# A change to a kernel

A Trainium2 kernel in Tile for eight cores. Each change is traced through the code before it is run; then its result is given, and at the end why.

## The inputs

From the reference program:

~~~python
D_MODEL = 1024
BATCH = 1
SEQ = 1024
DEPTH = 1
N_MIXERS = 2
N_HYENA_LAYERS = (DEPTH + N_MIXERS - 1) // N_MIXERS
N_NA_LAYERS = DEPTH // N_MIXERS
GRID_W = 64
RMS_EPS = 1e-6
HY_SHORT_CONV = 3
HY_EMB_DIM = 33
HY_N_BANDS = (HY_EMB_DIM - 1) // 2
HY_FILTER_WIDTH = 64
HY_FAST_DECAY_PCT = 0.3
HY_SLOW_DECAY_PCT = 1.5
HY_DECAY_TARGET = 1e-2
NA_HEADS = 16
NA_HEAD_DIM = D_MODEL // NA_HEADS
NA_KH = 8
NA_KW = 16
FFN_HIDDEN = -(-8 * D_MODEL // (3 * 256)) * 256
kernel_name = "hybrid_hyena_natten_encoder"
_drawn_inputs = setup_float32
def setup_float32(seed: int = 0) -> dict:
    key = jax.random.key(0)
    ks = iter(jax.random.split(key, 40))
    nrm = lambda shape, scale: scale * jax.random.normal(next(ks), shape, jnp.float32)
    D, F, NH, NN = D_MODEL, FFN_HIDDEN, N_HYENA_LAYERS, N_NA_LAYERS
    base_decay = jnp.abs(jnp.linspace(math.log(HY_DECAY_TARGET) / HY_SLOW_DECAY_PCT,
                                      math.log(HY_DECAY_TARGET) / HY_FAST_DECAY_PCT, D, dtype=jnp.float32))
    return {
        "x": nrm((BATCH, SEQ, D), 1.0),
        "norm_mix": 1.0 + nrm((DEPTH, D), 0.02),
        "norm_ffn": 1.0 + nrm((DEPTH, D), 0.02),
        "norm_final": 1.0 + nrm((D,), 0.02),
        "hy_w_in": nrm((NH, D, 3 * D), D ** -0.5),
        "hy_b_in": nrm((NH, 3 * D), 0.02),
        "hy_conv_w": nrm((NH, HY_SHORT_CONV, 3 * D), HY_SHORT_CONV ** -0.5),
        "hy_conv_b": nrm((NH, 3 * D), 0.02),
        "hy_f_w1": nrm((NH, HY_EMB_DIM, HY_FILTER_WIDTH), HY_EMB_DIM ** -0.5),
        "hy_f_b1": nrm((NH, HY_FILTER_WIDTH), 0.02),
        "hy_f_w2": nrm((NH, HY_FILTER_WIDTH, HY_FILTER_WIDTH), HY_FILTER_WIDTH ** -0.5),
        "hy_f_b2": nrm((NH, HY_FILTER_WIDTH), 0.02),
        "hy_f_w3": nrm((NH, HY_FILTER_WIDTH, HY_FILTER_WIDTH), HY_FILTER_WIDTH ** -0.5),
        "hy_f_b3": nrm((NH, HY_FILTER_WIDTH), 0.02),
        "hy_f_freq": 1.0 + nrm((NH, HY_FILTER_WIDTH), 0.02),
        "hy_f_wout": nrm((NH, HY_FILTER_WIDTH, 2 * D), HY_FILTER_WIDTH ** -0.5),
        "hy_decay": base_decay * (1.0 + nrm((NH, 2, D), 0.05)),
        "hy_skip": nrm((NH, D), 0.5),
        "hy_w_out": nrm((NH, D, D), D ** -0.5),
        "hy_b_out": nrm((NH, D), 0.02),
        "na_w_qkv": nrm((NN, D, 3 * D), D ** -0.5),
        "na_b_qkv": nrm((NN, 3 * D), 0.02),
        "na_rpb": nrm((NN, NA_HEADS, 2 * NA_KH - 1, 2 * NA_KW - 1), 0.02),
        "na_w_o": nrm((NN, D, D), D ** -0.5),
        "na_b_o": nrm((NN, D), 0.02),
        "ffn_w_gate": nrm((DEPTH, D, F), D ** -0.5),
        "ffn_w_up": nrm((DEPTH, D, F), D ** -0.5),
        "ffn_w_down": nrm((DEPTH, F, D), F ** -0.5),
    }
def setup_float32(seed=0):
    import zlib
    import numpy as np
    out = dict(_drawn_inputs(seed))
    spreads = {}
    factors = {'norm_mix': 3.148,
     'norm_ffn': 12.898,
     'norm_final': 8.961,
     'hy_b_in': 3.52,
     'hy_conv_b': 3.364,
     'hy_f_b1': 8.0,
     'hy_f_b2': 8.0,
     'hy_f_b3': 8.0,
     'hy_f_freq': 8.0,
     'hy_decay': 3.354,
     'hy_b_out': 22.552}
    for name, (base, spread) in spreads.items():
        noise = np.random.default_rng([zlib.crc32(name.encode()), seed]).standard_normal(out[name].shape)
        drawn = base * np.exp(spread * noise) if base else spread * noise
        out[name] = __import__('jax').numpy.asarray(drawn.astype(out[name].dtype))
    for name, factor in factors.items():
        out[name] = (out[name] * factor).astype(out[name].dtype)
    return out
def setup_inputs():
    return {k: jnp.asarray(v).astype(jnp.bfloat16) for k, v in setup_float32(0).items()}
~~~

## The kernel

This version passes the check below.

~~~python
import numpy as np
import ml_dtypes
from concourse import mybir
import concourse.bass as bass
from concourse.replica_groups import get_cc_xor_peer_info
BF = mybir.dt.bfloat16
F32 = mybir.dt.float32
ACT = mybir.ActivationFunctionType
ALU = mybir.AluOpType
EPS = 1e-6
ALL = [list(range(8))]
TWO_PI = 6.283185
MAGIC = 12582912.0
C8 = ("core_a", "core_b", "hbm")
NF = 4
SETS = ((0, 64), (64, 128))
def input_shard_spec():
    return {
        "hy_decay": (None, None, C8),
        "hy_skip": (None, C8),
        "ffn_w_gate": (None, None, "hbm"),
        "ffn_w_up": (None, None, "hbm"),
        "ffn_w_down": (None, "hbm", None),
    }
def _consts():
    bf = ml_dtypes.bfloat16
    n = np.arange(512)[:, None].astype(np.float64)
    j = np.arange(512)[None, :].astype(np.float64)
    th = np.pi * (2 * n + 1) * (4 * j + 1) / 4096.0
    mp = np.cos(th) + np.sin(th)
    mm = np.cos(th) - np.sin(th)
    perm = np.concatenate([np.arange(0, 512, 2), np.arange(1, 512, 2)])
    th1 = np.pi * (perm[:, None] + 1.0) * (4 * j + 1) / 2048.0
    cc, ss = np.cos(th1), np.sin(th1)
    def chunk(m):
        return m.reshape(4, 128, 512).transpose(1, 0, 2)
    fwd = np.stack([chunk(mp), chunk(mm)], axis=1)
    filt = np.stack([chunk(cc), chunk(ss)], axis=1)
    inv = np.stack([chunk(mp.T), chunk(mm.T)], axis=1)
    pos = np.concatenate([perm + 1, 1023 - perm])
    pos[1023] = 0
    L = 1024
    t = np.linspace(0.0, 1.0, L, dtype=np.float32).astype(np.float64)
    w = 2.0 * np.pi * np.arange(L) / L
    bands = np.linspace(1e-4, 15, 16)
    feat = np.concatenate([t[:, None], np.cos(bands[None] * w[:, None]), -np.sin(bands[None] * w[:, None])], axis=1)
    feat = feat[pos].T
    c0 = np.zeros((128, 592), np.float32)
    c0[0:33, 0:512] = feat[:, 0:512]
    c0[64:97, 0:512] = feat[:, 512:1024]
    c16 = c0[:, 512:528]
    c16[:, 0:8] = -t[pos].reshape(8, 128).T
    p = np.arange(128)
    c16[:, 8] = np.where(p % 2 == 0, 1.0, -1.0)
    c16[:, 9] = -c16[:, 8]
    c16[:, 10] = -0.5
    c0[:, 528:592] = np.eye(128).astype(bf).view(np.float32)
    return dict(
        fwd=np.ascontiguousarray(fwd).astype(bf),
        filt=np.ascontiguousarray(filt).astype(bf),
        inv=np.ascontiguousarray(inv).astype(bf),
        c0=c0,
    )
def kernel(tc, ins, outs):
    nc = tc.nc
    K = _consts()
    dr = {k: nc.inline_tensor(v, name="cst_" + k) for k, v in K.items()}
    out = outs[0]
    class Ordered:
        def __init__(self, eng):
            self.eng = eng
        def __getattr__(self, name):
            f = getattr(self.eng, name)
            return lambda *a, **k: tc.keep_in_program_order(f(*a, **k))
    vec, act, pool, pe = Ordered(nc.vector), Ordered(nc.scalar), Ordered(nc.gpsimd), Ordered(nc.tensor)
    sb = tc.alloc_tile_pool(name="sb", bufs=1)
    tmp = tc.alloc_tile_pool(name="tmp", bufs=2)
    psA = tc.alloc_tile_pool(name="psA", bufs=4, space=bass.MemoryType.PSUM)
    psB = tc.alloc_tile_pool(name="psB", bufs=4, space=bass.MemoryType.PSUM)
    turn = [0]
    def bank(name, shape=(128, 512), dt=F32, pool=None):
        if pool is None:
            turn[0] += 1
            pool = (psA, psB)[turn[0] % 2]
        return pool.tile(list(shape), dt, tag="b", name=name)
    def bankB(name, shape=(128, 512), dt=F32):
        return bank(name, shape, dt, psB)
    share = {
        "y1": "hh", "x1T": "hh", "xr": "ha", "h2X": "E", "aT": "win", "prr": "sq0", "prs": "sq1", "PQ": "muk", "GR": "hm01",
        "x2T": "hm01", "of": "muk", "x2g": "R1", "sq3": "R2", "x1g": "v", "sqT": "sq2", "sq3t": "s", "sq4": "v", "sq5": "x0g", "sq6": "R1", "sq7": "R2",
        "wd0": "filt", "wd1": "fwd", "oall0": "xT0", "oall1": "xT1",
    }
    def T(shape, dt, name):
        return sb.tile(list(shape), dt, name=name, tag=share.get(name, name))
    def after(inst, *deps):
        for d in deps:
            tc.add_manual_dep(inst.ins, d.ins.name, mybir.DependencyInfo(mybir.DependencyClass.Sync, mybir.DependencyReason.DATA), reason="hold")
    def load(out_, in_, *deps):
        d = nc.sync.dma_start(out=out_, in_=in_)
        tc.keep_in_program_order(d)
        after(d, *deps)
        return d
    mm, tr = pe.matmul, pe.transpose
    act.preload_act_table(ACT.Exp)
    dec = T([128, 2, 128], BF, "dec")
    act.dma_start(out=dec[:], in_=ins["hy_decay"][0:1].broadcast_to([128, 2, 128]))
    c16 = T([128, 16], F32, "c16")
    act.dma_start(out=c16[:], in_=dr["c0"][:, 512:528])
    c0 = T([128, 592], F32, "c0")
    act.dma_start(out=c0[:], in_=dr["c0"][:, :])
    w1d = T([112, 64], BF, "w1d")
    vec.memset(w1d[:], 0.0)
    for h in range(2):
        act.dma_start(out=w1d[64 * h:64 * h + 33, :], in_=ins["hy_f_w1"][0])
    rowsM = T([4, 128], BF, "rowsM")
    rowsG = T([8, 128], BF, "rowsG")
    load(rowsG[:], ins["norm_mix"].rearrange("o (c p) -> (o c) p", p=128))
    load(rowsM[3:4, :].rearrange("p (h c) -> p h c", h=2), ins["hy_f_b3"][0:1, :].unsqueeze(1).broadcast_to([1, 2, 64]))
    pid = nc.sync.partition_id()
    ch = bass.ds(pid * 128, 128)
    win = T([128, 8, 3, 128], BF, "win")
    wv = ins["hy_w_in"][0].rearrange("(k p) (g c) -> p k g c", p=128, g=3)
    xT = [T([128, 4, 1024], BF, "xT%d" % i) for i in range(2)]
    xv = ins["x"][0]
    xc = lambda c: xT[c // 4][:, c % 4, :]
    def loadx(i):
        tc.keep_in_program_order(nc.sync.dma_start_transpose(out=xT[i // 2][:, 2 * (i % 2):2 * (i % 2) + 2, :], in_=xv[:, 256 * i:256 * i + 256]))
    load(win[:, :, 2, :], wv[:, :, 2, ch])
    loadx(0)
    loadx(1)
    load(win[:, :, 1, :], wv[:, :, 1, ch])
    loadx(2)
    loadx(3)
    load(win[:, :, 0, :], wv[:, :, 0, ch])
    feat = c0[0:112, 0:512]
    ident = c0[:, 528:592].bitcast(BF)
    sgE = c16[:, 8:9]
    sgO = c16[:, 9:10]
    neg_half = c16[:, 10:11]
    w2d = T([128, 64], BF, "w2d")
    w3d = T([128, 64], BF, "w3d")
    rowsB = T([16, 128], BF, "rowsB")
    rowsL = T([24, 128], BF, "rowsL")
    wout2 = T([128, 2, 128], BF, "wout2")
    warm = T([128, 512], BF, "warm")
    vec.memset(warm[:], 1.0)
    def busy(n):
        pb = bank("pb")
        for _ in range(n):
            mm(pb[:], lhsT=warm[:, 0:128], rhs=warm[:], start=True, stop=True)
    def rowm(i, k):
        pool.dma_start(out=rowsM[i:i + 1, :].rearrange("p (h c) -> p h c", h=2), in_=ins[k][0:1, :].unsqueeze(1).broadcast_to([1, 2, 64]))
    for i, k in enumerate(("hy_f_freq", "hy_f_b1", "hy_f_b2")):
        rowm(i, k)
    for wd_, k in ((w2d, "hy_f_w2"), (w3d, "hy_f_w3")):
        for h in range(2):
            pool.dma_start(out=wd_[64 * h:64 * h + 64, :], in_=ins[k][0])
    mask2 = T([128, 128], BF, "mask2")
    vec.memset(mask2[:], 0.0)
    vec.memset(mask2[0:64, 0:64], 1.0)
    vec.memset(mask2[64:128, 64:128], 1.0)
    ones = T([128, 1], BF, "ones")
    vec.memset(ones[:], 1.0)
    zero8 = T([128, 8], BF, "zero8")
    vec.memset(zero8[:], 0.0)
    busy(9)
    dabs = T([128, 256], F32, "dabs")
    dec2 = dec[:].rearrange("p a b -> p (a b)")
    vec.scalar_tensor_tensor(out=dabs[:], in0=dec2, scalar=-1.0, in1=dec2, op0=ALU.mult, op1=ALU.max)
    E = T([128, 8, 256], BF, "E")
    for c in range(8):
        act.activation(out=E[:, c], in_=dabs[:], func=ACT.Exp, scale=c16[:, c:c + 1])
    act.preload_act_table(ACT.Silu)
    sq = [T([128, 1024], BF, "sq3t" if c == 3 else "sq%d" % c) for c in range(8)]
    def square(c):
        if c in (6,):
            vec.tensor_tensor(out=sq[c][:], in0=xc(c), in1=xc(c), op=ALU.mult)
        elif c in (1,):
            pool.tensor_tensor(out=sq[c][:], in0=xc(c), in1=xc(c), op=ALU.mult)
        else:
            act.activation(out=sq[c][:], in_=xc(c), func=ACT.Square)
    filt = T([128, 2, 4, 512], BF, "filt")
    load(filt[:], dr["filt"][:, :, :, :])
    load(rowsL[0:8, :], ins["norm_ffn"].rearrange("o (c p) -> (o c) p", p=128))
    load(rowsL[8:16, :], ins["norm_final"].rearrange("(c p) -> c p", p=128))
    load(rowsL[16:24, :], ins["hy_b_out"].rearrange("o (c p) -> (o c) p", p=128))
    xO = T([128, 8, 128], BF, "xO")
    for i in range(2):
        load(xO[:, 4 * i:4 * i + 4, :], xT[i][:, :, ch])
    fwd = T([128, 2, 4, 512], BF, "fwd")
    load(fwd[:], dr["fwd"][:, :, :, :])
    inv = T([128, 2, 4, 512], BF, "inv")
    load(inv[:], dr["inv"][:, :, :, :])
    wo = T([128, 8, 1024], BF, "wo")
    wov = ins["hy_w_out"][0].rearrange("(k p) d -> p k d", p=128)
    for i in range(2):
        load(wo[:, 4 * i:4 * i + 4], wov[:, 4 * i:4 * i + 4])
    wgv = ins["ffn_w_gate"][0].rearrange("(k p) f -> p k f", p=128)
    wuv = ins["ffn_w_up"][0].rearrange("(k p) f -> p k f", p=128)
    wdv = ins["ffn_w_down"][0].rearrange("(k p) d -> p k d", p=128)
    gu = []
    def load_gu(q, *deps):
        f0, f1 = 256 * q, min(256 * q + 256, 1408)
        t = T([128, 2, 8, f1 - f0], BF, "gu%d" % q)
        load(t[:, 0], wgv[:, :, f0:f1], *deps)
        load(t[:, 1], wuv[:, :, f0:f1], *deps)
        gu.append(t)
    load_gu(0)
    load_gu(1)
    load_gu(2)
    prM = bankB("prM", (128, 4), BF)
    tr(prM[:], rowsM[:], ident[0:4, 0:4])
    colsM = T([128, 4], F32, "colsM")
    vec.tensor_copy(out=colsM[:], in_=prM[:])
    s1 = T([128, 1], F32, "s1")
    vec.tensor_scalar(out=s1[:], in0=colsM[:, 0:1], scalar1=1.0 / (2 * np.pi), scalar2=None, op0=ALU.mult)
    s2 = T([128, 3], F32, "s2")
    vec.tensor_scalar(out=s2[:], in0=colsM[:, 1:4], scalar1=s1[:], scalar2=None, op0=ALU.mult)
    wf = []
    def wfold(w, p):
        t = T([p, 2, 64], F32, "wf%d" % len(wf))
        vec.tensor_tensor(out=t[:], in0=w[:].unsqueeze(1).broadcast_to([p, 2, 64]), in1=mask2[0:p].rearrange("p (a b) -> p a b", a=2), op=ALU.mult)
        wf.append(t)
    muk = T([128, 2, 512], F32, "muk")
    hm01 = T([128, 2, 512], F32, "hm01")
    h3 = T([128, 512], BF, "h3")
    hin = lambda l, c: feat[:, c] if l == 0 else hm01[:, l - 1, c]
    pm = {}
    def mlp_mm(l):
        for i in range(2):
            c = slice(256 * i, 256 * i + 256)
            pm[i] = bankB("pm%d%d" % (l, i), (128, 256))
            mm(pm[i][:], lhsT=wf[l][:].rearrange("p a b -> p (a b)"), rhs=hin(l, c), start=True, stop=True)
    def mlp_act(l):
        for i in range(2):
            c = slice(256 * i, 256 * i + 256)
            u, k = muk[:, 0, c], muk[:, 1, c]
            vec.tensor_scalar(out=u, in0=pm[i][:], scalar1=s1[:], scalar2=s2[:, l:l + 1], op0=ALU.mult, op1=ALU.add)
            vec.tensor_scalar(out=k, in0=u, scalar1=MAGIC, scalar2=MAGIC, op0=ALU.add, op1=ALU.subtract)
            vec.tensor_tensor(out=u, in0=u, in1=k, op=ALU.subtract)
            act.activation(out=hm01[:, l, c] if l < 2 else h3[:, c], in_=u, func=ACT.Sin, scale=TWO_PI)
    pz = {}
    def inproj(g, c0_, c1_):
        for hf in range(2):
            if c0_ == 0:
                pz[g, hf] = bank("pz%d%d" % (g, hf), pool=psA if g else psB)
            for c in range(c0_, c1_):
                mm(pz[g, hf][:], lhsT=win[:, c, g, :], rhs=xc(c)[:, 512 * hf:512 * hf + 512], start=(c == 0), stop=(c == 7))
    g1c = T([128, 8], BF, "g1c")
    def gain(g, eng, a, b):
        eng.tensor_tensor(out=win[:, a:b, g, :], in0=win[:, a:b, g, :], in1=g1c[:, a:b].unsqueeze(2).broadcast_to([128, b - a, 128]), op=ALU.mult)
    ms1 = T([128, 2, 8], F32, "ms1")
    def stats(i):
        pst = bankB("pst%d" % i, (128, 8))
        mm(pst[:], lhsT=warm[:, 0:128], rhs=zero8[:], start=True, stop=False)
        for c in range(4 * i, 4 * i + 4):
            for b in range(8):
                mm(pst[:, b:b + 1], lhsT=sq[c][:, 128 * b:128 * b + 128], rhs=ones[:], start=False, stop=(c == 4 * i + 3 and b == 7))
        return pst
    def evict_z(g, z):
        for hf in range(2):
            vec.tensor_tensor(out=z[:, 1 + 512 * hf:513 + 512 * hf], in0=pz[g, hf][:], in1=rbc1[:, 512 * hf:512 * hf + 512], op=ALU.mult)
    def conv(g, z):
        pc = []
        for hf in range(2):
            p = bank("pc%d%d" % (g, hf))
            for k in range(3):
                mm(p[:], lhsT=dg[g, k][:], rhs=z[:, 512 * hf + k:512 * hf + k + 512], start=(k == 0), stop=(k == 2))
            pc.append(p)
        return pc
    prG = bankB("prG", (128, 8), BF)
    tr(prG[:], rowsG[:], ident[0:8, 0:8])
    busy(2)
    wfold(w1d, 112)
    vec.tensor_copy(out=g1c[:], in_=prG[:])
    mlp_mm(0)
    gain(2, vec, 0, 4)
    mlp_act(0)
    wfold(w2d, 128)
    chp = bass.ds(nc.gpsimd.partition_id() * 128, 128)
    pool.dma_start(out=rowsB[0:9, :], in_=ins["hy_conv_w"].rearrange("o k (g c) -> (o k g) c", g=3)[:, chp])
    pool.dma_start(out=rowsB[9:12, :], in_=ins["hy_b_in"].rearrange("o (g c) -> (o g) c", g=3)[:, chp])
    pool.dma_start(out=rowsB[12:15, :], in_=ins["hy_conv_b"].rearrange("o (g c) -> (o g) c", g=3)[:, chp])
    pool.dma_start(out=rowsB[15:16, :], in_=ins["hy_skip"][:, :])
    for h in range(2):
        pool.dma_start(out=wout2[64 * h:64 * h + 64], in_=ins["hy_f_wout"][0].rearrange("w (d c) -> w d c", d=2)[:, :, chp])
    gain(2, pool, 4, 8)
    square(1)
    gain(1, pool, 4, 8)
    inproj(2, 0, 2)
    inproj(2, 2, 4)
    mlp_mm(1)
    gain(1, vec, 0, 4)
    square(0)
    mlp_act(1)
    wfold(w3d, 128)
    inproj(1, 0, 4)
    square(2)
    square(3)
    prB = bankB("prB", (128, 16), BF)
    tr(prB[:], rowsB[:], ident[0:16, 0:16])
    colsB = T([128, 16], F32, "colsB")
    vec.tensor_copy(out=colsB[:], in_=prB[:])
    zt = [T([128, 1026], BF, "zt%d" % i) for i in range(3)]
    for g in range(3):
        vec.tensor_scalar(out=zt[g][:, 0:1026:1025], in0=colsB[:, 9 + g:10 + g].broadcast_to([128, 2]), scalar1=-1.0, scalar2=None, op0=ALU.mult)
    cbias = T([128, 3], F32, "cbias")
    vec.tensor_tensor(out=cbias[:], in0=colsB[:, 0:3], in1=colsB[:, 3:6], op=ALU.add)
    vec.tensor_tensor(out=cbias[:], in0=cbias[:], in1=colsB[:, 6:9], op=ALU.add)
    vec.tensor_tensor(out=cbias[:], in0=cbias[:], in1=colsB[:, 9:12], op=ALU.mult)
    vec.tensor_tensor(out=cbias[:], in0=cbias[:], in1=colsB[:, 12:15], op=ALU.add)
    dg = {}
    for g in (2, 1):
        for k in range(3):
            dg[g, k] = T([128, 128], BF, "dg%d%d" % (g, k))
            pool.tensor_scalar(out=dg[g, k][:], in0=ident, scalar1=colsB[:, 3 * k + g:3 * k + g + 1], scalar2=None, op0=ALU.mult)
    gain(0, pool, 0, 8)
    inproj(2, 4, 6)
    inproj(1, 4, 6)
    square(4)
    mlp_mm(2)
    mlp_act(2)
    square(5)
    inproj(2, 6, 8)
    inproj(1, 6, 8)
    pst = stats(0)
    square(6)
    vec.tensor_scalar(out=ms1[:, 0], in0=pst[:], scalar1=1.0 / 1024.0, scalar2=EPS, op0=ALU.mult, op1=ALU.add)
    square(7)
    v = T([128, 1024], BF, "v")
    s = T([128, 1024], BF, "s")
    x0g = T([128, 1024], BF, "x0g")
    pst = stats(1)
    vec.scalar_tensor_tensor(out=ms1[:, 1], in0=pst[:], scalar=1.0 / 1024.0, in1=ms1[:, 0], op0=ALU.mult, op1=ALU.add)
    rs1 = T([128, 8], F32, "rs1")
    pool.tensor_tensor(out=rs1[:], in0=ms1[:, 1], in1=neg_half.broadcast_to([128, 8]), op=ALU.pow)
    identN = T([128, 128], BF, "identN")
    pool.tensor_scalar(out=identN[:], in0=ident, scalar1=-1.0, scalar2=None, op0=ALU.mult)
    for k in range(3):
        dg[0, k] = T([128, 128], BF, "dg0%d" % k)
    p00 = bankB("p00", (128, 1))
    mm(p00[:], lhsT=wout2[64:128, 0, :], rhs=h3[64:128, 511:512], start=True, stop=True)
    h00 = T([128, 1], F32, "h00")
    vec.tensor_copy(out=h00[:], in_=p00[:])
    vec.memset(h3[64:128, 511:512], 0.0)
    hh = T([128, 8, 256], BF, "hh")
    for q in range(4):
        ph = bankB("ph%d" % q, (128, 2, 256))
        for i in range(2):
            c = 2 * q + i
            b0 = 64 * (c // 4)
            mm(ph[:, i, :], lhsT=h3[b0:b0 + 64, 128 * (c % 4):128 * (c % 4) + 128],
               rhs=wout2[b0:b0 + 64].rearrange("p a b -> p (a b)"), start=True, stop=True)
        vec.tensor_tensor(out=hh[:, 2 * q:2 * q + 2, :], in0=ph[:], in1=E[:, 2 * q:2 * q + 2, :], op=ALU.mult)
    rs1h = T([128, 8], BF, "rs1h")
    vec.tensor_copy(out=rs1h[:], in_=rs1[:])
    ha = T([128, 8, 256], BF, "ha")
    prL = bankB("prL", (128, 24), BF)
    tr(prL[:], rowsL[:], ident[0:24, 0:24])
    colsL = T([128, 24], F32, "colsL")
    vec.tensor_copy(out=colsL[:], in_=prL[:])
    g2c, gfc, boc = colsL[:, 0:8], colsL[:, 8:16], colsL[:, 16:24]
    inproj(0, 0, 4)
    rbc1 = T([128, 1024], F32, "rbc1")
    for hf in range(2):
        prb1 = bankB("prb1%d" % hf, (128, 4, 128))
        for b in range(4):
            mm(prb1[:, b, :], lhsT=rs1h[:, 4 * hf + b:4 * hf + b + 1].broadcast_to([128, 128]), rhs=ident, start=True, stop=True)
        act.copy(out=rbc1[:, 512 * hf:512 * hf + 512], in_=prb1[:].rearrange("p a b -> p (a b)"))
    inproj(0, 4, 8)
    act.activation(out=ha[:], in_=hh[:], func=ACT.Abs)
    h00a = T([128, 1], F32, "h00a")
    act.activation(out=h00a[:], in_=h00[:], func=ACT.Abs)
    evict_z(2, zt[2])
    evict_z(1, zt[1])
    RC = T([128, 4, 2, 128], BF, "RC")
    RS = T([128, 4, 2, 128], BF, "RS")
    h0 = hh[:, :, 0:128]
    h1 = hh[:, :, 128:256]
    vec.tensor_tensor(out=RC[:, :, 0, :], in0=h0[:, 0:4], in1=h1[:, 0:4], op=ALU.add)
    pool.tensor_tensor(out=RS[:, :, 1, :], in0=h0[:, 0:4], in1=h1[:, 0:4], op=ALU.subtract)
    pool.tensor_tensor(out=RS[:, :, 0, :], in0=h0[:, 4:8], in1=h1[:, 4:8], op=ALU.add)
    vec.tensor_tensor(out=RC[:, :, 1, :], in0=h0[:, 4:8], in1=h1[:, 4:8], op=ALU.subtract)
    pc = conv(2, zt[2])
    for hf in range(2):
        act.activation(out=v[:, 512 * hf:512 * hf + 512], in_=pc[hf][:], func=ACT.Identity, bias=cbias[:, 2:3])
    pc = conv(1, zt[1])
    vec.scalar_tensor_tensor(out=s[:, 0:512], in0=pc[0][:], scalar=cbias[:, 1:2], in1=v[:, 0:512], op0=ALU.add, op1=ALU.mult)
    vec.scalar_tensor_tensor(out=s[:, 1023:511:-1], in0=pc[1][:], scalar=cbias[:, 1:2], in1=v[:, 512:1024], op0=ALU.add, op1=ALU.mult)
    evict_z(0, zt[0])
    for k in range(3):
        pool.tensor_scalar(out=dg[0, k][:], in0=ident, scalar1=colsB[:, 3 * k:3 * k + 1], scalar2=None, op0=ALU.mult)
    yrecv = T([128, 8, 128], BF, "yrecv")
    h2X = T([128, 2, 8, 128], BF, "h2X")
    prr = T([128, 8, 128], BF, "prr")
    oall = [T([128, 4, 1024], BF, "oall%d" % i) for i in range(2)]
    for o in oall:
        pool.memset(o[:].rearrange("p a b -> p (a b)").bitcast(F32), 0.0)
    GR = T([128, 4, 2, 2, 128], BF, "GR")
    def spectrum(jc):
        js = slice(128 * jc, 128 * jc + 128)
        pg = bank("pg%d" % jc, (128, 2, 2, 128))
        for par in range(2):
            for c in (2 * par, 2 * par + 1):
                mm(pg[:, par], lhsT=filt[:, 0, c, js], rhs=RC[:, c], start=(c == 2 * par), stop=False)
            for c in (2 * par, 2 * par + 1):
                mm(pg[:, par], lhsT=filt[:, 1, c, js], rhs=RS[:, c], start=False, stop=(par == 0 and c == 1))
        mm(pg[:, 1, 0, :], lhsT=warm[:, 0:128], rhs=Dk[:], start=False, stop=True)
        od = tmp.tile([128, 2, 128], F32, tag="od", name="od")
        act.copy(out=od[:], in_=pg[:, 1])
        vec.tensor_tensor(out=GR[:, jc, :, 0, :], in0=pg[:, 0], in1=od[:], op=ALU.add)
        vec.tensor_tensor(out=GR[:, jc, 0, 1, :], in0=od[:, 0], in1=pg[:, 0, 0], op=ALU.subtract)
        vec.tensor_tensor(out=GR[:, jc, 1, 1, :], in0=pg[:, 0, 1], in1=od[:, 1], op=ALU.subtract)
    psum_s = bank("ps_s", (128, 1))
    for c in range(8):
        for d in range(2):
            mm(psum_s[:], lhsT=ha[:, c, 128 * d:128 * d + 128], rhs=ones[:], start=(c == 0 and d == 0), stop=(c == 7 and d == 1))
    ssum = T([128, 1], F32, "ssum")
    vec.tensor_tensor(out=ssum[:], in0=psum_s[:], in1=h00a[:], op=ALU.add)
    ginv = T([128, 1], F32, "ginv")
    vec.reciprocal(out=ginv[:], in_=ssum[:])
    vec.tensor_scalar(out=ginv[:], in0=ginv[:], scalar1=1.0 / 2048.0, scalar2=None, op0=ALU.mult)
    dcol = T([128, 1], F32, "dcol")
    vec.scalar_tensor_tensor(out=dcol[:], in0=colsB[:, 15:16], scalar=ssum[:], in1=h00[:], op0=ALU.mult, op1=ALU.add)
    Dk = T([128, 128], BF, "Dk")
    pool.tensor_scalar(out=Dk[:], in0=ident, scalar1=dcol[:], scalar2=None, op0=ALU.mult)
    spectrum(0)
    psP = bank("psP", (128, 4, 128))
    psM = bank("psM", (128, 4, 128))
    for p, idn in ((psP, ident), (psM, identN)):
        for c in range(4):
            mm(p[:, c, :], lhsT=s[:, 128 * c:128 * c + 128], rhs=ident, start=True, stop=False)
            mm(p[:, c, :], lhsT=s[:, 512 + 128 * c:640 + 128 * c], rhs=idn[:], start=False, stop=True)
    R1 = T([128, 4, 2, 128], BF, "R1")
    R2 = T([128, 4, 2, 128], BF, "R2")
    vec.tensor_copy(out=R1[:, :, 0, :], in_=psP[:])
    act.activation(out=R1[:, :, 1, :], in_=psM[:], func=ACT.Copy, scale=sgE)
    vec.tensor_copy(out=R2[:, :, 0, :], in_=psM[:])
    act.activation(out=R2[:, :, 1, :], in_=psP[:], func=ACT.Copy, scale=sgO)
    PQ = T([128, 4, 2, 256], BF, "PQ")
    def forward(jc):
        pp = bank("pp%d" % jc, (128, 2, 256))
        for q, R in enumerate((R1, R2)):
            for c in range(4):
                mm(pp[:, q, :], lhsT=fwd[:, q, c, 128 * jc:128 * jc + 128], rhs=R[:, c].rearrange("p a b -> p (a b)"), start=(c == 0), stop=(c == 3))
        act.copy(out=PQ[:, jc], in_=pp[:])
    U = T([128, 4, 3, 128], BF, "U")
    V = T([128, 4, 3, 128], BF, "V")
    def product(hj):
        js = slice(2 * hj, 2 * hj + 2)
        P, Q = PQ[:, js, 0, :], PQ[:, js, 1, :]
        Gr = GR[:, js, 0].rearrange("p j a b -> p j (a b)")
        Gn = GR[:, js, 1].rearrange("p j a b -> p j (a b)")
        t1 = tmp.tile([128, 2, 256], BF, tag="t1", name="t1")
        t2 = tmp.tile([128, 2, 256], BF, tag="t2", name="t2")
        vec.tensor_tensor(out=t1[:], in0=P, in1=Gr, op=ALU.mult)
        vec.tensor_tensor(out=t2[:], in0=Q, in1=Gn, op=ALU.mult)
        vec.tensor_tensor(out=U[:, js, 0:2, :], in0=t1[:].rearrange("p j (a b) -> p j a b", a=2), in1=t2[:].rearrange("p j (a b) -> p j a b", a=2), op=ALU.add)
        t3 = tmp.tile([128, 2, 256], BF, tag="t1", name="t3")
        t4 = tmp.tile([128, 2, 256], BF, tag="t2", name="t4")
        vec.tensor_tensor(out=t3[:], in0=Q, in1=Gr, op=ALU.mult)
        vec.tensor_tensor(out=t4[:], in0=P, in1=Gn, op=ALU.mult)
        vec.tensor_tensor(out=V[:, js, 0:2, :], in0=t3[:].rearrange("p j (a b) -> p j a b", a=2), in1=t4[:].rearrange("p j (a b) -> p j a b", a=2), op=ALU.subtract)
        vec.tensor_scalar(out=V[:, js, 2, :], in0=V[:, js, 1, :], scalar1=-1.0, scalar2=None, op0=ALU.mult)
        vec.tensor_scalar(out=U[:, js, 2, :], in0=U[:, js, 1, :], scalar1=-1.0, scalar2=None, op0=ALU.mult)
    for jc in range(1, 4):
        spectrum(jc)
    forward(0)
    forward(1)
    product(0)
    forward(2)
    forward(3)
    product(1)
    pc = conv(0, zt[0])
    act.activation(out=x0g[:, 0:512], in_=pc[0][:], func=ACT.Identity, bias=cbias[:, 0:1])
    act.activation(out=x0g[:, 1023:511:-1], in_=pc[1][:], func=ACT.Identity, bias=cbias[:, 0:1])
    ym = [bank("ym%d" % i, (128, 256)) for i in range(2)]
    yp = [bank("yp%d" % i, (128, 256)) for i in range(2)]
    def inverse(y, i, jc, A, ca, B, cb, sg):
        a, b = 256 * i, 256 * i + 256
        mm(y[:], lhsT=A[:, jc, 0, :], rhs=inv[:, ca, jc, a:b], start=(jc == 0), stop=False)
        mm(y[:, 0::2], lhsT=B[:, jc, 2 - sg, :], rhs=inv[:, cb, jc, a:b:2], start=False, stop=False)
        mm(y[:, 1::2], lhsT=B[:, jc, 1 + sg, :], rhs=inv[:, cb, jc, a + 1:b:2], start=False, stop=(jc == 3))
    def inv_m(i, jc):
        inverse(ym[i], i, jc, V, 1, U, 0, 1)
    def inv_p(i, jc):
        inverse(yp[i], i, jc, U, 0, V, 1, 0)
    em = T([128, 512], F32, "em")
    for jc in (0, 1):
        for i in range(2):
            inv_m(i, jc)
            inv_p(i, jc)
    for i in range(2):
        for jc in (2, 3):
            inv_m(i, jc)
        act.activation(out=em[:, 256 * i:256 * i + 256], in_=ym[i][:], func=ACT.Copy, scale=ginv[:])
        for jc in (2, 3):
            inv_p(i, jc)
    busy(11)
    ysend = T([128, 1024], BF, "ysend")
    yt = T([128, 1024], BF, "yt")
    for i in range(2):
        a, b = 256 * i, 256 * i + 256
        vec.scalar_tensor_tensor(out=yt[:, a:b], in0=yp[i][:], scalar=ginv[:], in1=em[:, a:b], op0=ALU.mult, op1=ALU.add)
        vec.scalar_tensor_tensor(out=yt[:, 512 + a:512 + b], in0=yp[i][:], scalar=ginv[:], in1=em[:, a:b], op0=ALU.mult, op1=ALU.subtract)
        vec.tensor_tensor(out=ysend[:, a:b], in0=yt[:, a:b], in1=x0g[:, a:b], op=ALU.mult)
        vec.tensor_tensor(out=ysend[:, 1023 - a:1023 - b:-1], in0=yt[:, 512 + a:512 + b], in1=x0g[:, 512 + a:512 + b], op=ALU.mult)
    with tc.collective(replica_groups=ALL, shared_outs=[yrecv[:], h2X[:], prr[:], oall[0][:], oall[1][:]], sems=8, alternate_barrier_sems=True) as cc:
        def pair_send(dst, src, sem):
            for arm in tc.SwitchCoreId([mybir.EngineType.Pool], n=128):
                i = get_cc_xor_peer_info(arm.logical, 1, node_id_4=arm.node_id_4)
                cc.remote_dma(dst, src, remote_sem=sem, pid=i.peer_pid, routing_id=i.peer_routing_id, dma_engine_mask=i.peer_dma_mask)
            cc.wait_inc(sem, 16, acquire=[dst])
        inc = cc.remote_dma_broadcast_einops(yrecv[:], ysend[:].rearrange("p (s f) -> p s f", s=8), remote_sem=cc.sems[0], rearrange="R p S f -> S p R f")
        cc.wait_inc(cc.sems[0], inc, acquire=[yrecv[:]])
        x1T = T([128, 8, 128], F32, "x1T")
        x1g = T([128, 8, 128], BF, "x1g")
        sqT = T([128, 8, 128], BF, "sqT")
        pms = bank("pms", (128, 1))
        for dc in range(8):
            pw = bank("pw%d" % dc, (128, 128))
            for r in range(8):
                mm(pw[:], lhsT=wo[:, r, 128 * dc:128 * dc + 128], rhs=yrecv[:, r, :], start=(r == 0), stop=(r == 7))
            vec.scalar_tensor_tensor(out=x1T[:, dc, :], in0=pw[:], scalar=boc[:, dc:dc + 1], in1=xO[:, dc, :], op0=ALU.add, op1=ALU.add)
            act.activation(out=x1g[:, dc, :], in_=x1T[:, dc, :], func=ACT.Copy, scale=g2c[:, dc:dc + 1])
            pool.tensor_tensor(out=sqT[:, dc, :], in0=x1T[:, dc, :], in1=x1T[:, dc, :], op=ALU.mult)
        aT = T([128, 11, 2, 128], BF, "aT")
        rbc = T([128, 128], F32, "rbc")
        def gate_up_mm(hc, rhs, n):
            w = gu[hc // 2]
            i = hc % 2
            pf = bank("pf", (128, 2, n))
            for m in range(2):
                for k in range(8):
                    mm(pf[:, m, :], lhsT=w[:, m, k, 128 * i:128 * i + 128], rhs=rhs(k), start=(k == 0), stop=(k == 7))
            return pf
        def gate_up_ev(pf, n, rb, dst):
            g_, u_ = pf[:, 0, :], pf[:, 1, :]
            if rb:
                gt = tmp.tile([128, 2, 128], F32, tag="gt", name="gt")
                vec.tensor_tensor(out=gt[:], in0=pf[:], in1=rbc[:].unsqueeze(1).broadcast_to([128, 2, 128]), op=ALU.mult)
                g_, u_ = gt[:, 0, :], gt[:, 1, :]
            sl = tmp.tile([128, 256], BF, tag="sl", name="sl")
            act.activation(out=sl[:, 0:n], in_=g_, func=ACT.Silu)
            vec.tensor_tensor(out=dst, in0=u_, in1=sl[:, 0:n], op=ALU.mult)
        own = lambda k: x1g[:, k, :]
        pf0 = gate_up_mm(0, own, 128)
        for dc in range(8):
            mm(pms[:], lhsT=sqT[:, dc, :], rhs=ones[:], start=(dc == 0), stop=(dc == 7))
        ms2 = T([128, 1], F32, "ms2")
        vec.tensor_scalar(out=ms2[:], in0=pms[:], scalar1=1.0 / 1024.0, scalar2=EPS, op0=ALU.mult, op1=ALU.add)
        rs2 = T([128, 1], F32, "rs2")
        pool.tensor_tensor(out=rs2[:], in0=ms2[:], in1=neg_half, op=ALU.pow)
        rs2h = T([128, 1], BF, "rs2h")
        vec.tensor_copy(out=rs2h[:], in_=rs2[:])
        pf1 = gate_up_mm(1, own, 128)
        prb = bank("prb", (128, 128))
        mm(prb[:], lhsT=rs2h[:].broadcast_to([128, 128]), rhs=ident, start=True, stop=True)
        act.copy(out=rbc[:], in_=prb[:])
        for i in range(2):
            h2i = vec.tensor_tensor(out=h2X[:, 0, 4 * i:4 * i + 4, :], in0=x1g[:, 4 * i:4 * i + 4, :], in1=rbc[:].unsqueeze(1).broadcast_to([128, 4, 128]), op=ALU.mult)
        pair_send(h2X[:, 1], h2X[:, 0], cc.sems[1])
        for q in range(3, 6):
            load_gu(q, h2i)
        wd = [T([128, n, 1024], BF, "wd%d" % i) for i, n in enumerate((4, 4, 3))]
        for i, n in enumerate((4, 4, 3)):
            load(wd[i][:], wdv[:, 4 * i:4 * i + n], h2i)
        gate_up_ev(pf0, 128, True, aT[:, 0, 0, :])
        gate_up_ev(pf1, 128, True, aT[:, 1, 0, :])
        for hc in range(2, NF):
            gate_up_ev(gate_up_mm(hc, own, 128), 128, True, aT[:, hc, 0, :])
        for hc in range(NF, 11):
            gate_up_ev(gate_up_mm(hc, lambda k: h2X[:, :, k, :], 256), 256, False, aT[:, hc].rearrange("p a b -> p (a b)"))
        for hc in range(NF):
            gate_up_ev(gate_up_mm(hc, lambda k: h2X[:, 1, k, :], 128), 128, False, aT[:, hc, 1, :])
        prs = T([128, 8, 128], BF, "prs")
        xr = T([128, 8, 128], F32, "xr")
        order = list(range(NF, 11)) + list(range(NF))
        def down(dst, dc, side, t0, t1):
            for n, hc in enumerate(order):
                mm(dst, lhsT=wd[hc // 4][:, hc % 4, 128 * dc:128 * dc + 128], rhs=aT[:, hc, side, t0:t1], start=(n == 0), stop=(n == 10))
        for i in range(2):
            cs = slice(4 * i, 4 * i + 4)
            pd = bank("pd%d" % i, (128, 4, 128))
            for d in range(4):
                down(pd[:, d, :], 4 * i + d, 1, 0, 128)
            act.copy(out=prs[:, cs], in_=pd[:])
            pair_send(prr[:, cs], prs[:, cs], cc.sems[2 + i])
        for i in range(2):
            cs = slice(4 * i, 4 * i + 4)
            vec.tensor_tensor(out=xr[:, cs], in0=x1T[:, cs], in1=prr[:, cs], op=ALU.add)
        x2T = T([128, 8, 128], F32, "x2T")
        x2g = T([128, 8, 128], BF, "x2g")
        sq3 = T([128, 8, 128], BF, "sq3")
        of = T([64, 2, 1024], BF, "of")
        ov = out[0].rearrange("(r t) d -> t r d", t=128)
        po = {}
        def rows_mm(t, i):
            t0, t1 = SETS[t]
            p = po[t, i] = bank("po%d%d" % (t, i), (128, 4, t1 - t0))
            for d in range(4):
                down(p[:, d, :], 4 * i + d, 0, t0, t1)
        def rows_ev(t, i):
            t0, t1 = SETS[t]
            cs = slice(4 * i, 4 * i + 4)
            vec.tensor_tensor(out=x2T[:, cs, t0:t1], in0=po[t, i][:], in1=xr[:, cs, t0:t1], op=ALU.add)
            act.activation(out=sq3[:, cs, t0:t1], in_=x2T[:, cs, t0:t1], func=ACT.Square, scale=1.0 / 32.0)
            vec.tensor_tensor(out=x2g[:, cs, t0:t1], in0=x2T[:, cs, t0:t1], in1=gfc[:, cs].unsqueeze(2).broadcast_to([128, 4, t1 - t0]), op=ALU.mult)
        def rows_out(t):
            t0, t1 = SETS[t]
            n = t1 - t0
            pm3 = bank("pm3%d" % t, (n, 1))
            for dc in range(8):
                mm(pm3[:], lhsT=sq3[:, dc, t0:t1], rhs=ones[:], start=(dc == 0), stop=(dc == 7))
            ms3 = T([n, 1], F32, "ms3%d" % t)
            vec.tensor_scalar(out=ms3[:], in0=pm3[:], scalar1=EPS, scalar2=None, op0=ALU.add)
            rs3 = T([n, 1], F32, "rs3%d" % t)
            pool.tensor_tensor(out=rs3[:], in0=ms3[:], in1=neg_half[0:n], op=ALU.pow)
            o = of[0:n, t, :]
            for i in range(2):
                pt3 = bank("pt3%d%d" % (t, i), (n, 4, 128), BF)
                for d in range(4):
                    tr(pt3[:, d, :], x2g[:, 4 * i + d, t0:t1], ident)
                src = pt3[:].rearrange("p a b -> p (a b)")
                if i == 0:
                    vec.tensor_scalar(out=o[:, 0:512], in0=src, scalar1=rs3[:], scalar2=None, op0=ALU.mult)
                else:
                    act.activation(out=o[:, 512:1024], in_=src, func=ACT.Copy, scale=rs3[:])
            for arm in tc.SwitchCoreId([mybir.EngineType.Pool], n=128):
                rank = arm.logical % 8
                if rank:
                    p = get_cc_xor_peer_info(arm.logical, rank, node_id_4=arm.node_id_4)
                    cc.remote_dma(oall[rank // 4][t0:t1, rank % 4, :], o, remote_sem=cc.sems[4 + 2 * t + rank // 4], pid=p.peer_pid, routing_id=p.peer_routing_id, dma_engine_mask=p.peer_dma_mask)
                else:
                    cc.wait_inc(cc.sems[4 + 2 * t], 48, acquire=[oall[0][t0:t1]])
                    cc.wait_inc(cc.sems[5 + 2 * t], 32, acquire=[oall[1][t0:t1]])
            load(ov[t0:t1, 0, :], o)
            load(ov[t0:t1, 1:4, :], oall[0][t0:t1, 1:4])
            load(ov[t0:t1, 4:8, :], oall[1][t0:t1])
        rows_mm(0, 0)
        rows_ev(0, 0)
        rows_mm(0, 1)
        rows_ev(0, 1)
        rows_mm(1, 0)
        rows_out(0)
        rows_ev(1, 0)
        rows_mm(1, 1)
        rows_ev(1, 1)
        rows_out(1)
    psB.release()
    psA.release()
    tmp.release()
    sb.release()
~~~

## The check

Each version is built for the chip and then run in the instruction-level simulator with its race detector on. The run must end, and the outputs must be finite and agree with the reference within bounds. A version can fail by a data race, a semaphore race, a deadlock, NaN or inf, wrong values, a read of memory that it has not written, or a refusal by the build. The simulator fills memory that was never written with NaN and refuses most reads of bytes that still belong to an earlier tile. Tile gives a tile its slot at its first write; tiles of one tag take their slots in the order in which the code first writes them, while other ready work may be reordered; a deadlock over slots is found when the kernel is built.

## Change 1, to the kernel above

~~~diff
--- before.py
+++ after.py
@@ -76,12 +76,13 @@
     sb = tc.alloc_tile_pool(name="sb", bufs=1)
     tmp = tc.alloc_tile_pool(name="tmp", bufs=2)
     psA = tc.alloc_tile_pool(name="psA", bufs=4, space=bass.MemoryType.PSUM)
-    psB = tc.alloc_tile_pool(name="psB", bufs=4, space=bass.MemoryType.PSUM)
+    psB = tc.alloc_tile_pool(name="psB", bufs=2, space=bass.MemoryType.PSUM)
+    psC = tc.alloc_tile_pool(name="psC", bufs=2, space=bass.MemoryType.PSUM)
     turn = [0]
     def bank(name, shape=(128, 512), dt=F32, pool=None):
         if pool is None:
             turn[0] += 1
-            pool = (psA, psB)[turn[0] % 2]
+            pool = (psA, psB, psA, psC)[turn[0] % 4]
         return pool.tile(list(shape), dt, tag="b", name=name)
     def bankB(name, shape=(128, 512), dt=F32):
         return bank(name, shape, dt, psB)
@@ -108,16 +109,13 @@
     act.dma_start(out=c16[:], in_=dr["c0"][:, 512:528])
     c0 = T([128, 592], F32, "c0")
     act.dma_start(out=c0[:], in_=dr["c0"][:, :])
-    w1d = T([112, 64], BF, "w1d")
+    w1d = T([128, 64], BF, "w1d")
     vec.memset(w1d[:], 0.0)
-    for h in range(2):
-        act.dma_start(out=w1d[64 * h:64 * h + 33, :], in_=ins["hy_f_w1"][0])
     rowsM = T([4, 128], BF, "rowsM")
     rowsG = T([8, 128], BF, "rowsG")
-    load(rowsG[:], ins["norm_mix"].rearrange("o (c p) -> (o c) p", p=128))
-    load(rowsM[3:4, :].rearrange("p (h c) -> p h c", h=2), ins["hy_f_b3"][0:1, :].unsqueeze(1).broadcast_to([1, 2, 64]))
     pid = nc.sync.partition_id()
     ch = bass.ds(pid * 128, 128)
+    load(rowsG[:], ins["norm_mix"].rearrange("o (c p) -> (o c) p", p=128))
     win = T([128, 8, 3, 128], BF, "win")
     wv = ins["hy_w_in"][0].rearrange("(k p) (g c) -> p k g c", p=128, g=3)
     xT = [T([128, 4, 1024], BF, "xT%d" % i) for i in range(2)]
@@ -125,8 +123,8 @@
     xc = lambda c: xT[c // 4][:, c % 4, :]
     def loadx(i):
         tc.keep_in_program_order(nc.sync.dma_start_transpose(out=xT[i // 2][:, 2 * (i % 2):2 * (i % 2) + 2, :], in_=xv[:, 256 * i:256 * i + 256]))
+    loadx(0)
     load(win[:, :, 2, :], wv[:, :, 2, ch])
-    loadx(0)
     loadx(1)
     load(win[:, :, 1, :], wv[:, :, 1, ch])
     loadx(2)
@@ -150,11 +148,13 @@
             mm(pb[:], lhsT=warm[:, 0:128], rhs=warm[:], start=True, stop=True)
     def rowm(i, k):
         pool.dma_start(out=rowsM[i:i + 1, :].rearrange("p (h c) -> p h c", h=2), in_=ins[k][0:1, :].unsqueeze(1).broadcast_to([1, 2, 64]))
-    for i, k in enumerate(("hy_f_freq", "hy_f_b1", "hy_f_b2")):
+    def stack(w, k, n):
+        pool.dma_start(out=w[:].rearrange("(h p) c -> h p c", h=2)[:, 0:n, :], in_=ins[k][0].unsqueeze(0).broadcast_to([2, n, 64]))
+    stack(w1d, "hy_f_w1", 33)
+    for i, k in enumerate(("hy_f_freq", "hy_f_b1", "hy_f_b2", "hy_f_b3")):
         rowm(i, k)
-    for wd_, k in ((w2d, "hy_f_w2"), (w3d, "hy_f_w3")):
-        for h in range(2):
-            pool.dma_start(out=wd_[64 * h:64 * h + 64, :], in_=ins[k][0])
+    stack(w2d, "hy_f_w2", 64)
+    stack(w3d, "hy_f_w3", 64)
     mask2 = T([128, 128], BF, "mask2")
     vec.memset(mask2[:], 0.0)
     vec.memset(mask2[0:64, 0:64], 1.0)
@@ -173,7 +173,7 @@
     act.preload_act_table(ACT.Silu)
     sq = [T([128, 1024], BF, "sq3t" if c == 3 else "sq%d" % c) for c in range(8)]
     def square(c):
-        if c in (6,):
+        if c in (5, 6):
             vec.tensor_tensor(out=sq[c][:], in0=xc(c), in1=xc(c), op=ALU.mult)
         elif c in (1,):
             pool.tensor_tensor(out=sq[c][:], in0=xc(c), in1=xc(c), op=ALU.mult)
@@ -219,7 +219,7 @@
     wf = []
     def wfold(w, p):
         t = T([p, 2, 64], F32, "wf%d" % len(wf))
-        vec.tensor_tensor(out=t[:], in0=w[:].unsqueeze(1).broadcast_to([p, 2, 64]), in1=mask2[0:p].rearrange("p (a b) -> p a b", a=2), op=ALU.mult)
+        vec.tensor_tensor(out=t[:], in0=w[0:p].unsqueeze(1).broadcast_to([p, 2, 64]), in1=mask2[0:p].rearrange("p (a b) -> p a b", a=2), op=ALU.mult)
         wf.append(t)
     muk = T([128, 2, 512], F32, "muk")
     hm01 = T([128, 2, 512], F32, "hm01")
@@ -243,7 +243,7 @@
     def inproj(g, c0_, c1_):
         for hf in range(2):
             if c0_ == 0:
-                pz[g, hf] = bank("pz%d%d" % (g, hf), pool=psA if g else psB)
+                pz[g, hf] = bank("pz%d%d" % (g, hf), pool=psA if g else psC)
             for c in range(c0_, c1_):
                 mm(pz[g, hf][:], lhsT=win[:, c, g, :], rhs=xc(c)[:, 512 * hf:512 * hf + 512], start=(c == 0), stop=(c == 7))
     g1c = T([128, 8], BF, "g1c")
@@ -263,7 +263,7 @@
     def conv(g, z):
         pc = []
         for hf in range(2):
-            p = bank("pc%d%d" % (g, hf))
+            p = bank("pc%d%d" % (g, hf), pool=psA)
             for k in range(3):
                 mm(p[:], lhsT=dg[g, k][:], rhs=z[:, 512 * hf + k:512 * hf + k + 512], start=(k == 0), stop=(k == 2))
             pc.append(p)
@@ -317,16 +317,16 @@
     gain(0, pool, 0, 8)
     inproj(2, 4, 6)
     inproj(1, 4, 6)
+    square(5)
+    square(6)
     square(4)
+    square(7)
     mlp_mm(2)
     mlp_act(2)
-    square(5)
     inproj(2, 6, 8)
     inproj(1, 6, 8)
     pst = stats(0)
-    square(6)
     vec.tensor_scalar(out=ms1[:, 0], in0=pst[:], scalar1=1.0 / 1024.0, scalar2=EPS, op0=ALU.mult, op1=ALU.add)
-    square(7)
     v = T([128, 1024], BF, "v")
     s = T([128, 1024], BF, "s")
     x0g = T([128, 1024], BF, "x0g")
@@ -344,7 +344,7 @@
     vec.tensor_copy(out=h00[:], in_=p00[:])
     vec.memset(h3[64:128, 511:512], 0.0)
     hh = T([128, 8, 256], BF, "hh")
-    for q in range(4):
+    def tap(q):
         ph = bankB("ph%d" % q, (128, 2, 256))
         for i in range(2):
             c = 2 * q + i
@@ -352,6 +352,12 @@
             mm(ph[:, i, :], lhsT=h3[b0:b0 + 64, 128 * (c % 4):128 * (c % 4) + 128],
                rhs=wout2[b0:b0 + 64].rearrange("p a b -> p (a b)"), start=True, stop=True)
         vec.tensor_tensor(out=hh[:, 2 * q:2 * q + 2, :], in0=ph[:], in1=E[:, 2 * q:2 * q + 2, :], op=ALU.mult)
+    tap(0)
+    inproj(0, 0, 2)
+    tap(1)
+    tap(2)
+    inproj(0, 2, 4)
+    tap(3)
     rs1h = T([128, 8], BF, "rs1h")
     vec.tensor_copy(out=rs1h[:], in_=rs1[:])
     ha = T([128, 8, 256], BF, "ha")
@@ -360,7 +366,6 @@
     colsL = T([128, 24], F32, "colsL")
     vec.tensor_copy(out=colsL[:], in_=prL[:])
     g2c, gfc, boc = colsL[:, 0:8], colsL[:, 8:16], colsL[:, 16:24]
-    inproj(0, 0, 4)
     rbc1 = T([128, 1024], F32, "rbc1")
     for hf in range(2):
         prb1 = bankB("prb1%d" % hf, (128, 4, 128))
@@ -384,10 +389,22 @@
     pc = conv(2, zt[2])
     for hf in range(2):
         act.activation(out=v[:, 512 * hf:512 * hf + 512], in_=pc[hf][:], func=ACT.Identity, bias=cbias[:, 2:3])
+    psum_s = bankB("ps_s", (128, 1))
+    for c in range(8):
+        for d in range(2):
+            mm(psum_s[:], lhsT=ha[:, c, 128 * d:128 * d + 128], rhs=ones[:], start=(c == 0 and d == 0), stop=(c == 7 and d == 1))
+    ssum = T([128, 1], F32, "ssum")
+    vec.tensor_tensor(out=ssum[:], in0=psum_s[:], in1=h00a[:], op=ALU.add)
+    ginv = T([128, 1], F32, "ginv")
+    vec.reciprocal(out=ginv[:], in_=ssum[:])
+    vec.tensor_scalar(out=ginv[:], in0=ginv[:], scalar1=1.0 / 2048.0, scalar2=None, op0=ALU.mult)
+    dcol = T([128, 1], F32, "dcol")
+    vec.scalar_tensor_tensor(out=dcol[:], in0=colsB[:, 15:16], scalar=ssum[:], in1=h00[:], op0=ALU.mult, op1=ALU.add)
+    Dk = T([128, 128], BF, "Dk")
+    vec.tensor_scalar(out=Dk[:], in0=ident, scalar1=dcol[:], scalar2=None, op0=ALU.mult)
     pc = conv(1, zt[1])
     vec.scalar_tensor_tensor(out=s[:, 0:512], in0=pc[0][:], scalar=cbias[:, 1:2], in1=v[:, 0:512], op0=ALU.add, op1=ALU.mult)
     vec.scalar_tensor_tensor(out=s[:, 1023:511:-1], in0=pc[1][:], scalar=cbias[:, 1:2], in1=v[:, 512:1024], op0=ALU.add, op1=ALU.mult)
-    evict_z(0, zt[0])
     for k in range(3):
         pool.tensor_scalar(out=dg[0, k][:], in0=ident, scalar1=colsB[:, 3 * k:3 * k + 1], scalar2=None, op0=ALU.mult)
     yrecv = T([128, 8, 128], BF, "yrecv")
@@ -399,7 +416,7 @@
     GR = T([128, 4, 2, 2, 128], BF, "GR")
     def spectrum(jc):
         js = slice(128 * jc, 128 * jc + 128)
-        pg = bank("pg%d" % jc, (128, 2, 2, 128))
+        pg = bank("pg%d" % jc, (128, 2, 2, 128), pool=psB if jc < 2 else None)
         for par in range(2):
             for c in (2 * par, 2 * par + 1):
                 mm(pg[:, par], lhsT=filt[:, 0, c, js], rhs=RC[:, c], start=(c == 2 * par), stop=False)
@@ -411,22 +428,9 @@
         vec.tensor_tensor(out=GR[:, jc, :, 0, :], in0=pg[:, 0], in1=od[:], op=ALU.add)
         vec.tensor_tensor(out=GR[:, jc, 0, 1, :], in0=od[:, 0], in1=pg[:, 0, 0], op=ALU.subtract)
         vec.tensor_tensor(out=GR[:, jc, 1, 1, :], in0=pg[:, 0, 1], in1=od[:, 1], op=ALU.subtract)
-    psum_s = bank("ps_s", (128, 1))
-    for c in range(8):
-        for d in range(2):
-            mm(psum_s[:], lhsT=ha[:, c, 128 * d:128 * d + 128], rhs=ones[:], start=(c == 0 and d == 0), stop=(c == 7 and d == 1))
-    ssum = T([128, 1], F32, "ssum")
-    vec.tensor_tensor(out=ssum[:], in0=psum_s[:], in1=h00a[:], op=ALU.add)
-    ginv = T([128, 1], F32, "ginv")
-    vec.reciprocal(out=ginv[:], in_=ssum[:])
-    vec.tensor_scalar(out=ginv[:], in0=ginv[:], scalar1=1.0 / 2048.0, scalar2=None, op0=ALU.mult)
-    dcol = T([128, 1], F32, "dcol")
-    vec.scalar_tensor_tensor(out=dcol[:], in0=colsB[:, 15:16], scalar=ssum[:], in1=h00[:], op0=ALU.mult, op1=ALU.add)
-    Dk = T([128, 128], BF, "Dk")
-    pool.tensor_scalar(out=Dk[:], in0=ident, scalar1=dcol[:], scalar2=None, op0=ALU.mult)
     spectrum(0)
-    psP = bank("psP", (128, 4, 128))
-    psM = bank("psM", (128, 4, 128))
+    psP = bank("psP", (128, 4, 128), pool=psA)
+    psM = bank("psM", (128, 4, 128), pool=psA)
     for p, idn in ((psP, ident), (psM, identN)):
         for c in range(4):
             mm(p[:, c, :], lhsT=s[:, 128 * c:128 * c + 128], rhs=ident, start=True, stop=False)
@@ -437,6 +441,7 @@
     act.activation(out=R1[:, :, 1, :], in_=psM[:], func=ACT.Copy, scale=sgE)
     vec.tensor_copy(out=R2[:, :, 0, :], in_=psM[:])
     act.activation(out=R2[:, :, 1, :], in_=psP[:], func=ACT.Copy, scale=sgO)
+    evict_z(0, zt[0])
     PQ = T([128, 4, 2, 256], BF, "PQ")
     def forward(jc):
         pp = bank("pp%d" % jc, (128, 2, 256))
@@ -647,6 +652,7 @@
         rows_mm(1, 1)
         rows_ev(1, 1)
         rows_out(1)
+    psC.release()
     psB.release()
     psA.release()
     tmp.release()
~~~

### Trace

1. The diff, hunk by hunk.
 - Pools: `psB` drops from 4 to 2 bufs, `psC` gets 2, and the rotation becomes `(psA, psB, psA, psC)[turn % 4]`.
 - `w1d` grows to [128, 64]. Its two ACT loads and the SP load of `rowsM[3:4]` go. `rowsG` loads after `pid`, and `loadx(0)` precedes the win load.
 - New `stack` on the Pool queue fills `w1d`, `w2d`, `w3d`, and `rowm` now writes four rows.
 - `square(5)` goes to VectorE, and squares 5, 6 and 7 come earlier. `wfold` slices `w[0:p]`.
 - `pz0x` goes to psC and `conv` to psA. `tap(q)` interleaves with `inproj(0, ...)`.
 - The `psum_s`..`Dk` block moves between conv(2) and conv(1), with `Dk` on VectorE. `pg0`, `pg1` use psB, and `psP`, `psM` use psA.
 - `evict_z(0, zt[0])` moves after R1/R2. `psC.release()` is added.

2. PSUM space. 4 + 2 + 2 = 8 banks, one bank per padded tile. The largest tiles, (128, 512) F32 and (128, 2, 256) F32, are 2048 bytes. That is exactly PSUM's eight banks. Release order psC, psB, psA, tmp, sb is the reverse of allocation.

3. Can psB with two slots lock up early? Its writes run pb, prM, prG, pm00, pm01, pm10, pm11, prB, pm20, pm21, pst0, pst1, p00, ph0..ph3, prL, prb10, prb11, ps_s, pg0, pg1. First trip: pm00 and pm01 need prM and prG free, and `tensor_copy(out=colsM...)` and `tensor_copy(out=g1c...)` stand before `mlp_mm(0)`. Middle: prB takes pm10's slot, read in `mlp_act(1)` earlier, and pm21 takes prB's slot, read by the `colsB` copy. Last: pg1 takes ps_s's slot, read by `ssum`. No two later writes precede a pending reader, so no cycle forms here.

4. psA. The order is pb (turn 2), pz20, pz21, pz10, pz11, pc20, pc21, pc10, pc11, psP, psM. pz11 needs pb's slot, and pb has only its matmuls. pc20 needs pz20, whose readers are in `evict_z(2, zt[2])`, emitted before conv(2). psP and psM need pc20 and pc21, read by the two Identity activations into `v`. Those activations precede conv(1).

5. psC and the delayed `evict_z(0)`. pz00 and pz01 hold both psC slots from `inproj(0, 0, 2)` until `evict_z(0, zt[0])`. Does any rotating bank ask for psC between? Turns 1 and 2 are the two early `busy` calls. Everything else up to R1/R2 names its pool explicitly. Turn 3 is pg2, index 3, psC, and `spectrum(2)` comes after the eviction in program order. VectorE's R1/R2 copies before the eviction wait for psP/psM matmuls, which need `s`, not zt[0]. The suspicion ends there.

6. Later turns: pg3 4 A, pp0 5 B, pp1 6 A, pp2 7 C, pp3 8 A, pc00 and pc01 A, ym0 9 B, ym1 10 A, yp0 11 C, yp1 12 A, pb 13 B. Live at the inverse: one in B, two in A, one in C. pb takes pp0's old slot, already read by `act.copy(out=PQ...)`.

7. Collective part. pms is turn 14 (A) but first written after pf0. pw0..pw7 are turns 15..22, each read in its own trip. pf0 23 C, pf1 24 A, prb 25 B: at most pms and pf1 wait in A and pf0 in C. The hc loop runs turns 26..38, each read by its `gate_up_ev` before the next write. pd0 39 C, pd1 40 A, po00 41 B, po01 42 A, po10 43 C, pm30 44 A, pt300 45 B, pt301 46 A, po11 47 C. po11 follows `rows_ev(1, 0)`, so C is never over two. pm31, pt310 and pt311 find read slots.

8. Split accumulation. `inproj(0, 0, 2)` opens both pz0x with `start=(c == 0)`, and trips 2..3 and 4..7 carry no start. The `tap` matmuls between go to psB. Zero regions are per bank, so no bits of pz0x are cleared.

9. Moved block. `ha` and `h00a` are activated before `evict_z(2)`. `h00` is copied near p00. `colsB[:, 15:16]` comes from prB. `ssum`, `dcol` and `Dk` keep their names, and `Dk` is written before `spectrum(0)` is called. `Dk` on VectorE reads bf16 SBUF with an fp32 [128, 1] scalar, which is legal. PE reaches ps_s after conv(2), which waits on VectorE's earlier eviction. No crossing wait.

10. Squares. `square(5)` writes tag x0g and squares 6 and 7 write R1 and R2. `stats(1)` reads them, and x0g, R1, R2 are written later. xT1 loads stand earlier. `oall` memsets still follow the last `inproj` reads of xT and the xO loads.

11. Loads. `rowsM` rows 0..3 all come from `rowm` before `tr(prM...)`. `w1d` is zeroed over 128 partitions, then rows 0..32 and 64..96 are filled. `wfold(w1d, 112)` reads 112 rows and pairs with `feat` of 112. Features 33..63 and 97..111 meet zero weights. The removed ACT loads carried no wait that others used.

12. The `stack` destination: `w[:].rearrange("(h p) c -> h p c", h=2)[:, 0:n, :]`. Dim 0 steps 64 partitions, count 2; dim 1 steps one partition, count 33 or 64. The Trainium skill's DMA page warns that a later dim stepping whole partitions builds and runs but mis-addresses on silicon. Were the simulator to copy that, w2d partitions 1..63 would stay unwritten and `wfold(w2d, 128)` would meet NaN. The same page says that such a pattern builds. Taken as a flat pattern, element (h, p, c) lands at partition 64h + p, column c, exactly what the two old DMAs wrote. The source `broadcast_to([2, n, 64])` has equal shape, and a source may repeat. Whether the simulator follows the flat reading is not in the printed lines. This remains open as a real danger on hardware.

13. Weighing. Slots, accumulation groups, tags and moved reads all close. The riskiest new access is the `stack` destination; under the flat reading, `(h p) c -> h p c` with `[:, 0:n, :]` covers the same bytes as before, and the memset plus Tile's tracked dependency closes the rest of w1d. The forecast is that the version passes, with failure by unwritten w2d rows (G), or a refusal, as the main alternatives.

Verdict before the run: it passes the check (chance of passing: 69 in 100).

### Result

The version read memory that it had not written, or went out of bounds.

~~~text
concourse.bass_interp.WorkerFailure: Worker process crashed during simulation: 1 (exit code 1), 2 (exit code 1), 3 (exit code 1), 4 (exit code 1), 5 (exit code 1), 6 (exit code 1), 7 (exit code 1), 8 (exit code 1)
Worker 1 raised ValueError: w1d_116: access pattern [[4096, 2], [1, 2112]] at element offset 0, with 2-byte elements, spans bytes [0, 4224) of each partition, counted from the tensor's first byte there, but the tensor's bytes there are [0, 128). On trn2 a run past the end does not wrap into the next partition: it lands on whatever is allocated after the tensor in the same one. Keep the access inside the tensor, or allocate one tensor that covers the whole range
(The other workers' errors are in this exception's `raised`, and on stderr.)
~~~

## Trying a fix

Step 12 named the danger but then judged the pattern sound. For `w1d_116`, [4096, 2] is its 64-partition jump in 64-element rows, and [1, 2112] is 33 rows folded into one run: 4224 bytes against 128. The repair puts partitions in dim 0, in `stack`, for `w1d`, `w2d` and `w3d`.

~~~diff
--- before.py
+++ after.py
@@ -150,5 +150,6 @@
         pool.dma_start(out=rowsM[i:i + 1, :].rearrange("p (h c) -> p h c", h=2), in_=ins[k][0:1, :].unsqueeze(1).broadcast_to([1, 2, 64]))
     def stack(w, k, n):
-        pool.dma_start(out=w[:].rearrange("(h p) c -> h p c", h=2)[:, 0:n, :], in_=ins[k][0].unsqueeze(0).broadcast_to([2, n, 64]))
+        for h in range(2):
+            pool.dma_start(out=w[64 * h:64 * h + n, :], in_=ins[k][0])
     stack(w1d, "hy_f_w1", 33)
     for i, k in enumerate(("hy_f_freq", "hy_f_b1", "hy_f_b2", "hy_f_b3")):
~~~

Each transfer now names n consecutive partitions from 0 or 64 and stays inside a 64-element row, so the bounds fault goes for all three weights, and every row that `wfold` reads is written or zeroed. Three more Pool transfers appear, with no new tile and no added bytes. The remaining risk is a fault hidden until now in the tighter psB and psC rotation or the moved `evict_z(0, zt[0])`; the slot orders recounted show none. Chance of passing: 88 in 100.

The patched version passed the check.

The run confirms that partitions belong in dim 0 of each destination: the patched version passed. Step 12 had named this danger but then judged the pattern sound, so it did not forecast the fault. The patch cures the fault and adds no explicit wait. It gives up only the fold of each weight's two copies into one, with six Pool transfers instead of three. The upper halves could instead be issued through `act.dma_start`, as `w1d` was before the change. The patched version was not run on a chip.

## Why change 1 failed

The deciding rule is on the Trainium skill's DMA page: the partition comes from dim 0 alone, and a later step runs on inside that partition's row. Before the change, each half had its own DMA, as in `w1d[64 * h:64 * h + 33, :]`, so dim 0 carried the partitions.

On a chip. The same page reports, measured on trn2, that such a DMA builds and puts its data in unrelated SBUF bytes. `w1d` partitions 1 to 32 and 65 to 96 would keep their memset zeros. This kernel on a chip: not run.

The trace in hindsight. Step 12 went wrong. It quoted the destination and the skill's warning, then chose "Taken as a flat pattern, element (h, p, c) lands at partition 64h + p", the reading that the warning denies. It left the choice to the simulator's unseen behaviour, although one comparison of the later dims' span with the tensor's row would have shown the overrun.

Its fallback named a later symptom, unwritten `w2d` rows and NaN, but `w1d` is stacked first and already runs out of bounds.

Step 11 stated that "rows 0..32 and 64..96 are filled" before the pattern was tested. Step 13 then let the memset and "Tile's tracked dependency" close the rest of `w1d`, though neither changes where the DMA writes.

The slot and turn counts in steps 3 to 7 recount correctly. The same slip for `w2d` and `w3d` sat in the one line of `stack`, and the patched version is free of it.

To carry over. When separate per-half DMAs are folded into one whose SBUF side is a view like `(h p) c -> h p c`, check that partitions appear only in dim 0, and compare the later dims' byte span with the tensor's own row. If another dim with a count above 1 steps partitions, forecast a failure; only a destination walked through a DGE shape register is exempt.
